# A change to a kernel

A Trainium2 kernel in Tile. Each change is traced through the code before it is run; then its result is given, and at the end why.

## The inputs

From the reference program:

~~~python
D_MODEL = 1024
BATCH = 1
SEQ = 1024
DEPTH = 2
DEC_BATCH = 8
DEC_SEQ = 16
PAST_LEN = 1024
CHUNK = 64
Q_BLOCK = 128
N_EVEN = (DEPTH + 1) // 2
N_ODD = DEPTH // 2
D_A = D_MODEL
D_B = D_MODEL
CONV_W = 31
HB_DK = 128
HB_HEADS = D_B // HB_DK
HB_DV = D_B // HB_HEADS
D_C = 2 * D_MODEL
HC_HEADS = 16
HC_DIM = D_C // HC_HEADS // 2
IN_EVEN = 3 * D_A + 4 * D_B
IN_ODD = 4 * D_C
ALPHA = (2.0 * DEPTH) ** 0.25
BETA = (8.0 * DEPTH) ** -0.25
EPS = 1e-5
kernel_name = "hybrid_stream_conv_hgrn2_diffattn_step"
_drawn_inputs = setup_inputs
def setup_inputs(seed: int = 0) -> dict:
    key = jax.random.key(seed)
    ks = jax.random.split(key, 24)
    nrm = jax.random.normal
    f32 = jnp.float32
    return {
        "x_prompt": nrm(ks[0], (BATCH, SEQ, D_MODEL), f32),
        "x_sample": nrm(ks[1], (DEC_BATCH, DEC_SEQ, D_MODEL), f32),
        "state_conv": 0.5 * nrm(ks[2], (N_EVEN, DEC_BATCH, CONV_W - 1, D_A), f32),
        "state_hgrn": 0.5 * nrm(ks[3], (N_EVEN, DEC_BATCH, HB_HEADS, HB_DK, HB_DV), f32),
        "cache_k": nrm(ks[4], (N_ODD, DEC_BATCH, PAST_LEN, HC_HEADS, 2 * HC_DIM), f32),
        "cache_v": nrm(ks[5], (N_ODD, DEC_BATCH, PAST_LEN, HC_HEADS, 2 * HC_DIM), f32),
        "w_in_even": nrm(ks[6], (N_EVEN, D_MODEL, IN_EVEN), f32) * D_MODEL ** -0.5,
        "w_out_even": nrm(ks[7], (N_EVEN, D_A + D_B, D_MODEL), f32) * (D_A + D_B) ** -0.5 * BETA,
        "conv_w": nrm(ks[8], (N_EVEN, CONV_W, D_A), f32) * CONV_W ** -0.5,
        "conv_b": 0.01 * nrm(ks[9], (N_EVEN, D_A), f32),
        "conv_ln_g": 1.0 + 0.02 * nrm(ks[10], (N_EVEN, D_A), f32),
        "conv_ln_b": 0.02 * nrm(ks[11], (N_EVEN, D_A), f32),
        "hgrn_lb_logits": nrm(ks[12], (N_EVEN, D_B), f32),
        "hgrn_norm_g": 1.0 + 0.02 * nrm(ks[13], (N_EVEN, HB_DV), f32),
        "w_in_odd": nrm(ks[14], (N_ODD, D_MODEL, IN_ODD), f32) * D_MODEL ** -0.5,
        "w_out_odd": nrm(ks[15], (N_ODD, D_C, D_MODEL), f32) * D_C ** -0.5 * BETA,
        "lam_q1": 0.1 * nrm(ks[16], (N_ODD, HC_DIM), f32),
        "lam_k1": 0.1 * nrm(ks[17], (N_ODD, HC_DIM), f32),
        "lam_q2": 0.1 * nrm(ks[18], (N_ODD, HC_DIM), f32),
        "lam_k2": 0.1 * nrm(ks[19], (N_ODD, HC_DIM), f32),
        "subln_g": 1.0 + 0.02 * nrm(ks[20], (N_ODD, 2 * HC_DIM), f32),
        "post_ln_g": 1.0 + 0.02 * nrm(ks[21], (DEPTH, D_MODEL), f32),
        "post_ln_b": 0.02 * nrm(ks[22], (DEPTH, D_MODEL), f32),
    }
def setup_inputs(seed=0):
    import zlib
    import numpy as np
    out = dict(_drawn_inputs(seed))
    spreads = {}
    factors = {'state_hgrn': 8.0,
     'conv_b': 8.0,
     'conv_ln_g': 28.996,
     'conv_ln_b': 25.907,
     'hgrn_norm_g': 23.623,
     'lam_q1': 3.073,
     'lam_q2': 3.058,
     'subln_g': 32.041}
    for name, (base, spread) in spreads.items():
        noise = np.random.default_rng([zlib.crc32(name.encode()), seed]).standard_normal(out[name].shape)
        drawn = base * np.exp(spread * noise) if base else spread * noise
        out[name] = __import__('jax').numpy.asarray(drawn.astype(out[name].dtype))
    for name, factor in factors.items():
        out[name] = (out[name] * factor).astype(out[name].dtype)
    return out
~~~

## The kernel

This version passes the check below. Parts that the changes do not touch are left out, as marked.

~~~python
import math
from contextlib import ExitStack
import concourse.bass as bass
import concourse.tile as tile
from concourse import mybir
from concourse._compat import with_exitstack
F32 = mybir.dt.float32
F32R = mybir.dt.float32r
AF = mybir.ActivationFunctionType
ALU = mybir.AluOpType
AX = mybir.AxisListType
PSUM = bass.MemoryType.PSUM
P = 128
D = 1024
KT = D // P
TP = 1024
NS = 8
SQ = 16
T = TP + NS * SQ
NT = T // P
G = 3
GW = T // G
CONVW = 31
HB = 8
HC = 16
# ... lines 26 to 29 left out
LAM_INIT = 0.8 - 0.6 * math.exp(-0.3 * 1)
NEG = -1.0e30
class Ctx:
    pass
def f32(ap):
    return ap.bitcast(F32)
def split(c, src, hi, lo, lo_eng=None):
    nc = c.nc
    nc.scalar.copy(hi, src)
    (lo_eng or nc.vector).tensor_tensor(lo, src, f32(hi), ALU.subtract)
class WStream:
    def __init__(self, c, raw_bufs=2, split_bufs=2):
        self.c, self.items, self.ahead = c, [], raw_bufs
        c.wraw = c.outer.enter_context(c.tc.tile_pool(name="wraw", bufs=raw_bufs))
        c.wsp = c.outer.enter_context(c.tc.tile_pool(name="wsp", bufs=split_bufs))
        self.raw, self.parts, self.pos = {}, {}, 0
    def add_cols(self, w, col, eng):
        self.items.append((w[:, col : col + P].rearrange("(k p) n -> p k n", p=P), eng))
    def add_rows(self, w, row, eng):
        self.items.append((w[row : row + P, :], eng))
    def add_half(self, w, k, n, eng):
        self.items.append(
            (w[k * P : (k + 2) * P, n * 512 : (n + 1) * 512].rearrange("(b p) e -> p b e", p=P), eng)
        )
    def _load(self, i):
        if i in self.raw or i >= len(self.items) or i < self.pos:
            return
        t = self.c.wraw.tile([P, D], F32, tag="raw", name="w_raw")
        src = self.items[i][0]
        dst = t if len(src.shape) == 2 else t.rearrange("p (k n) -> p k n", k=src.shape[1])
        self.c.nc.sync.dma_start(out=dst, in_=src)
        self.raw[i] = t
    def _split(self, i):
        if i in self.parts or i >= len(self.items):
            return
        self._load(i)
        t = self.raw.pop(i)
        hi = self.c.wsp.tile([P, D], F32R, tag="wh", name="w_hi")
        lo = self.c.wsp.tile([P, D], F32R, tag="wl", name="w_lo")
        split(self.c, t, hi, lo, self.items[i][1])
        self.parts[i] = (hi, lo)
# ... lines 71 to 73 left out
    def get(self):
        i = self.pos
        self._split(i)
        self._load(i + 1)
        self._split(i + 1)
        self.pos = i + 1
        for n in range(i + 2, i + 2 + self.ahead):
# ... lines 81 to 87 stand in the diff
        next(gens[i][0], None)
    for g, _ in gens:
        for _ in g:
            pass
def pri(c, gen, offset):
    while True:
        if offset:
            with c.tc.high_priority(offset):
                r = next(gen, gen)
        else:
            r = next(gen, gen)
# ... lines 99 to 104 stand in the diff
            inst.ins, c.marks[-c.pace].ins.name,
            mybir.DependencyInfo(mybir.DependencyClass.NoSync, mybir.DependencyReason.DATA), reason="pace",
        )
def dense(c, w, g):
    nc = c.nc
    wh, wl = w
    ps = c.pdn.tile([P, GW], F32, tag="dn", name="dn")
    xh, xl = c.xh[g], c.xl[g]
    for k in range(KT):
        kk = slice(k * P, (k + 1) * P)
# ... lines 115 to 118 left out
        nc.tensor.matmul(ps, lhsT=wl[:, kk], rhs=xh[:, k, :], start=False, stop=(k == KT - 1))
    return ps
def transpose_x(c, src, i):
    nc = c.nc
    g, o = divmod(i, G)
    for half in range(2):
        ps = c.ptr.tile([P, 4, P], F32, tag="tr", name="xT_ps")
# ... lines 126 to 132 left out
def alloc_x(c, pool):
    c.xh = [pool.tile([P, KT, GW], F32R, name=f"xh{g}") for g in range(G)]
    c.xl = [pool.tile([P, KT, GW], F32R, name=f"xl{g}") for g in range(G)]
# ... lines 136 to 141 left out
def norm_rows(c, zt):
    nc = c.nc
    st = c.tsm.tile([P, 2, 6], F32, tag="lns", name="bn_st")
    for h in range(2):
        nc.vector.bn_stats(out=st[:, h, :], in_=zt[:, h * 512 : (h + 1) * 512])
    mv = c.tsm.tile([P, 2], F32, tag="lnm", name="bn_mv")
    nc.vector.bn_aggr(out=mv, in_=st)
    r = rstd_of(c, c.tsm, mv[:, 1:2], 1, "lnr")
    nc.vector.scalar_tensor_tensor(zt, zt, mv[:, 0:1], c.lng[:, 0, :], ALU.subtract, ALU.mult)
    nc.vector.scalar_tensor_tensor(zt, zt, r, c.lng[:, 1, :], ALU.mult, ALU.add)
def branch_a(c, j, a):
    nc = c.nc
    u = c.tu.tile([P, 30 + TP + NS * 46], F32, tag="u", name="u")
    c.u[j] = u
    us = u[:, 30 + TP :].rearrange("p (s r) -> p s r", r=46)
# ... lines 157 to 161 left out
    wg = c.ws.get()
    sg = []
    for g in range(G):
        pg = dense(c, wg, g)
        s = c.tg.tile([P, GW], F32, tag="sg", name="sg")
        nc.scalar.activation(s, pg, AF.Sigmoid)
        sg.append(s)
        yield
    ps = c.ptr.tile([P, 2, 120], F32, tag="tr", name="st_ps")
# ... lines 171 to 173 left out
    wa = c.ws.get()
    for g in range(G):
        pa = dense(c, wa, g)
        n = GW if g < 2 else TP - 2 * GW
        nc.vector.tensor_tensor(u[:, 30 + g * GW : 30 + g * GW + n], pa[:, :n], sg[g][:, :n], ALU.mult)
        if g == 2:
            nc.vector.tensor_tensor(
                us[:, :, 30:46],
                pa[:, n:].rearrange("p (s r) -> p s r", r=SQ),
                sg[g][:, n:].rearrange("p (s r) -> p s r", r=SQ),
                ALU.mult,
            )
        yield
def conv_branch(c, j, a):
    nc = c.nc
    u = c.u.pop(j)
    us = u[:, 30 + TP :].rearrange("p (s r) -> p s r", r=46)
    cv = c.tcv.tile([P, T], F32, tag="cv", name="cv")
    cs = cv[:, TP:].rearrange("p (s r) -> p s r", r=SQ)
    for k in range(CONVW):
        wk = c.vec[:, j, k : k + 1]
        if k == 0:
            nc.vector.tensor_scalar(cv[:, :TP], u[:, 0:TP], wk, c.vec[:, j, 31:32], ALU.mult, ALU.add)
            nc.vector.tensor_scalar(cs, us[:, :, 0:SQ], wk, c.vec[:, j, 31:32], ALU.mult, ALU.add)
        else:
            nc.vector.scalar_tensor_tensor(cv[:, :TP], u[:, k : k + TP], wk, cv[:, :TP], ALU.mult, ALU.add)
            nc.vector.scalar_tensor_tensor(cs, us[:, :, k : k + SQ], wk, cs, ALU.mult, ALU.add)
        if k == 3:
            ps = c.ptr.tile([P, 3, P], F32, tag="tr", name="cb_ps")
            cc = c.tst.tile([P, 2, 120], F32, tag="cc", name="cc")
            nc.gpsimd.tensor_copy(cc.rearrange("p b (s r) -> p (b s) r", r=30), us[:, :, 16:46])
            nc.tensor.transpose(out=ps[:30, 2, :], in_=u[:, TP : TP + 30], identity=c.ident)
# ... lines 206 to 226 left out
def branch_b(c, j, a):
# ... lines 228 to 253 left out
    for g in range(G):
        ps = dense(c, w, g)
        vt = c.tg.tile([P, GW], F32, tag="vt", name="vt")
# ... lines 257 to 277 left out
def hgrn_head(c, j, a):
# ... lines 279 to 283 left out
    for g in range(G):
# ... lines 285 to 288 left out
        def level(idx, qq):
            for ch in range(3):
                for b in range(4):
                    t0 = ch * P + 32 * b
# ... lines 293 to 302 left out
        for i in range(7):
            L = 1 << i
            if L <= 16:
                level(i + 1, q)
            elif L == 32:
                for ch in range(prompt):
                    for b in (0, 2):
                        t0 = ch * P + 32 * b
# ... lines 311 to 317 left out
            else:
                for ch in range(prompt):
                    t0 = ch * P
# ... lines 321 to 324 left out
            nb = n // (2 * L)
# ... lines 326 to 372 left out
            po = c.pos.tile([P, P], F32, tag="os", name="o_ps")
# ... lines 374 to 377 left out
            pst = c.pos.tile([P, P], F32, tag="os", name="s_ps")
# ... lines 379 to 387 left out
            po = c.pos.tile([P, P], F32, tag="os", name="os_ps")
# ... lines 389 to 406 left out
                ps = c.pos.tile([P, 2, P], F32, tag="os", name="sn_ps")
# ... lines 408 to 428 left out
        c.late.append(lambda g=g, o=o, z=z: hgrn_out(c, j, g, o, z))
        yield
def hgrn_out(c, j, g, o, z):
    nc = c.nc
    pt = c.ptr.tile([P, 3, P], F32, tag="tr", name="oT_ps")
    for ch in range(3):
        nc.tensor.transpose(out=pt[:, ch, :], in_=o[:, ch, :], identity=c.ident)
    ob = c.to.tile([P, GW], F32, tag="obT", name="obT")
    nc.vector.scalar_tensor_tensor(ob, pt.rearrange("p c t -> p (c t)"), c.hng, z, ALU.mult, ALU.mult)
    nc.gpsimd.dma_start(out=c.m_d[g][D + j * P : D + (j + 1) * P, :], in_=ob)
# ... lines 439 to 442 left out
def channel_stat(c, out, src, func, **kw):
    nc = c.nc
    for g in range(G):
        sl = slice(g * GW, (g + 1) * GW)
        ps = c.pos.tile([P, GW], F32, tag="os", name="stat_ps")
        nc.tensor.matmul(ps, lhsT=c.ones_d, rhs=src[:, sl], start=True, stop=True)
        nc.scalar.activation(out[:, sl], ps, func, **kw)
def conv_norm(c):
# ... lines 451 to 453 left out
    yield
    for j in range(KT):
# ... lines 456 to 464 left out
        yield
# ... lines 466 to 468 left out
    for j in range(KT):
# ... lines 470 to 473 left out
        yield
def branch_a_out(c, j, a):
    nc = c.nc
    w = c.ws.get()
    gj, bj = c.vec[:, j, 32:33], c.vec[:, j, 33:34]
    for g in range(G):
        cn = c.tf.tile([P, GW], F32, tag="f", name="cn")
        nc.sync.dma_start(out=cn, in_=c.conv_d[j][:, g * GW : (g + 1) * GW])
        ps = dense(c, w, g)
        z = c.tz.tile([P, GW], F32, tag="z", name="za")
        silu_psum(c, z, ps)
        s = c.tk.tile([P, GW], F32, tag="k", name="cs")
# ... lines 486 to 490 left out
        yield
def load_m(c, g, k, w=GW):
    m = c.tm.tile([P, GW], F32, tag="m", name="m")
    c.nc.sync.dma_start(out=m[:, :w], in_=c.m_d[g][k * P : (k + 1) * P, :w])
    return m
def split_m(c, m):
    mh = c.tm.tile([P, GW], F32R, tag="mh", name="mh")
    ml = c.tm.tile([P, GW], F32R, tag="ml", name="ml")
    split(c, m, mh, ml)
    return mh, ml
def out_even(c, a):
    nc = c.nc
    order = [(g, k) for g in range(G) for k in EVEN_K]
    ms = {}
    def stage(i):
        if i < len(order) and i not in ms:
            ms[i] = load_m(c, *order[i])
    parts = {}
    stage(0)
    stage(1)
    for i, (g, k) in enumerate(order):
        first, last = k == EVEN_K[0], k == EVEN_K[-1]
        if first:
            acc = [[c.pac.tile([P, 512], F32, tag=f"ac{t}{n}", name="acc") for n in range(2)] for t in range(3)]
        for n in (i, i + 1):
            if n < len(order) and n not in parts:
                stage(n)
                parts[n] = split_m(c, ms.pop(n))
        stage(i + 2)
        mh, ml = parts.pop(i)
        wh, wl = c.ws.get()
        for t in range(3):
            tt = slice(t * P, (t + 1) * P)
            for n in range(2):
                sl = slice(n * 512, (n + 1) * 512)
                ps = acc[t][n]
                nc.tensor.matmul(ps, lhsT=mh[:, tt], rhs=wh[:, sl], start=first, stop=False)
                nc.tensor.matmul(ps, lhsT=mh[:, tt], rhs=wl[:, sl], start=False, stop=False)
                nc.tensor.matmul(ps, lhsT=ml[:, tt], rhs=wh[:, sl], start=False, stop=last)
        if not last:
# ... lines 531 to 537 stand in the diff
                sl = slice(n * 512, (n + 1) * 512)
                nc.vector.scalar_tensor_tensor(zt[:, sl], xr[:, sl], ALPHA, acc[t][n], ALU.mult, ALU.add)
            norm_rows(c, zt)
            nc.sync.dma_start(out=c.x1_d[ti], in_=zt)
            transpose_x(c, zt, ti)
EVEN_K = list(range(KT, 2 * KT)) + list(range(KT))
def even_layer(c, a):
    nc, tc = c.nc, c.tc
    with ExitStack() as es:
        pool = lambda name, bufs, **kw: es.enter_context(tc.tile_pool(name=name, bufs=bufs, reuse_waits="tile", **kw))
        alloc_x(c, pool("xin", 1))
        c.pdn, c.ptr = pool("pdn", 2, space=PSUM), pool("ptr", 2, space=PSUM)
        with tc.tile_pool(name="xld", bufs=3, reuse_waits="tile") as xld:
            xts = []
            for i in range(NT):
                if i == 3:
                    c.ws.prime()
                xt = xld.tile([P, D], F32, tag="xt", name="xt")
                nc.sync.dma_start(out=xt, in_=c.x_rows(i))
                transpose_x(c, xt, i)
        c.plev, c.pos = pool("plev", 1, space=PSUM), pool("pos", 2, space=PSUM)
        cst = pool("cst0", 1)
        c.csum = cst.tile([P, T], F32, name="csum")
        c.vec = cst.tile([P, KT, 36], F32, name="vec")
# ... lines 562 to 573 left out
        nc.gpsimd.memset(c.ones_d, 1.0 / D)
        for t in c.att + c.att_s:
            nc.gpsimd.memset(t, 0.0)
        with tc.tile_pool(name="vr", bufs=1, side="right", reuse_waits="tile") as vp:
            vr = vp.tile([36, D], F32, name="vr")
            nc.sync.dma_start(out=vr[0:31, :], in_=a.conv_w[0])
            for i, v in enumerate((a.conv_b, a.conv_ln_g, a.conv_ln_b, a.hgrn_lb_logits)):
                nc.sync.dma_start(out=vr[31 + i : 32 + i, :], in_=v)
            nc.sync.dma_start(out=vr[35:36, 0:P], in_=a.hgrn_norm_g)
            vps = c.ptr.tile([P, KT, 36], F32, tag="tr", name="vec_ps")
            for j in range(KT):
                n = 36 if j == 0 else 35
                nc.tensor.transpose(out=vps[:, j, :n], in_=vr[:n, j * P : (j + 1) * P], identity=c.ident[:n, :n])
# ... lines 587 to 590 left out
        mx, ex, sm = (cst.tile([P, HB], F32, name=n) for n in ("mx", "ex", "sm"))
# ... lines 592 to 594 left out
        nc.vector.reciprocal(sm, ex)
        nc.vector.tensor_tensor(ex, ex, sm, ALU.mult)
# ... lines 597 to 605 left out
        for j in range(HB):
            weave((branch_b(c, j, a), 12), (pri(c, conv_branch(c, j, a), int(OPT["conv_pri"])), 31), (flusher(c), 4))
            if j + 2 < KT:
                weave((pri(c, hgrn_head(c, j, a), int(OPT["lev_pri"])), HGRN_STEPS), (branch_a(c, j + 2, a), 6))
            elif j == HB - 2:
                run(hgrn_head(c, j, a))
        gates = (x for j in range(KT) for x in branch_a_out(c, j, a))
        weave((pri(c, hgrn_head(c, HB - 1, a), int(OPT["lev_pri"])), HGRN_STEPS), (conv_norm(c), 17))
# ... lines 614 to 616 left out
    alloc_x(c, c.x1T.enter_context(tc.tile_pool(name="x1T", bufs=1, reuse_waits="tile")))
    with ExitStack() as es:
        pool = lambda name, bufs, **kw: es.enter_context(tc.tile_pool(name=name, bufs=bufs, reuse_waits="tile", **kw))
        c.tm, c.tz2, c.tsm = pool("tm", 3), pool("tz2", 2), pool("tsm", 3)
        c.lng = pool("lngp", 1).tile([P, 2, D], F32, name="lng")
        nc.gpsimd.dma_start(out=c.lng[:, 0, :], in_=a.post_ln_g[0].partition_broadcast(P))
        nc.gpsimd.dma_start(out=c.lng[:, 1, :], in_=a.post_ln_b[0].partition_broadcast(P))
        c.pac, c.ptr = pool("pac", 1, space=PSUM), pool("ptr", 2, space=PSUM)
        out_even(c, a)
def run(g):
    for _ in g:
        pass
def head_of(c, h):
    return c.heads.setdefault(h, Ctx())
def odd_keys(c, h, a):
    nc = c.nc
    hd = head_of(c, h)
    hd.ks = ks = [c.tqk.tile([P, TP], F32R, tag="ks", name="ks") for _ in range(2)]
    hd.kl = kl = c.tqk2.tile([P, TP], F32R, tag="kl", name="kl")
    w = c.ws.get()
    for g in range(G):
        ps = dense(c, w, g)
        n = GW if g < 2 else TP - 2 * GW
        sl = slice(g * GW, g * GW + n)
# ... lines 641 to 653 left out
        nb = 3 if g < 2 else 2
# ... lines 655 to 660 left out
def odd_values(c, h, a):
# ... lines 662 to 665 left out
    for g in range(G):
        ps = dense(c, w, g)
        vt = c.tst.tile([P, GW], F32, tag="kt", name="vt")
# ... lines 669 to 677 left out
def odd_queries(c, h, a):
# ... lines 679 to 682 left out
    for g in range(G):
        ps = dense(c, w, g)
        n = GW if g < 2 else TP - 2 * GW
        sl = slice(g * GW, g * GW + n)
# ... lines 687 to 697 left out
def odd_order():
    if OPT["ord"] == "qkv":
        first = [("q", 0), ("k", 0), ("v", 0), ("q", 1)]
        steps = [[("k", h + 1), ("v", h + 1), ("q", h + 2)] for h in range(HC)]
    elif OPT["ord"] == "kqv":
        first = [("k", 0), ("q", 0), ("v", 0), ("k", 1)]
        steps = [[("q", h + 1), ("v", h + 1), ("k", h + 2)] for h in range(HC)]
    else:
        first = [("k", 0), ("v", 0), ("q", 0)]
        steps = [[("k", h + 1), ("v", h + 1), ("q", h + 1)] for h in range(HC)]
    return first, [[x for x in s if x[1] < HC] for s in steps]
# ... lines 709 to 713 left out
def prompt_attention(c, h, a):
# ... lines 715 to 720 left out
    def scores(qb):
# ... lines 722 to 726 left out
        both = c.psc.tile([P, 2, 512], F32, tag="sc", name="sc") if nh == 1 and OPT["both"] else None
        for m in range(2):
            r = slice(64 * m, 64 * m + 64)
            if nh == 1 and OPT["small"]:
                sc = c.ptr.tile([P, 512], F32, tag="tr", name="sc1").unsqueeze(1)
            else:
                sc = c.psc.tile([P, 2, 512], F32, tag="sc", name="sc") if both is None else both[:, m : m + 1, :]
# ... lines 734 to 742 left out
            if both is None:
                nc.vector.memset(sc[0:64, nh - 1, w - 64 : w], NEG)
                nc.vector.tensor_reduce(nm[:, m : m + 1], sc[:, :nh, :w], AX.XY, ALU.max, negate=True)
            elif m == 1:
                nc.vector.memset(both[0:64, :, w - 64 : w], NEG)
                nc.vector.tensor_reduce(nm, both[:, :, :w], AX.X, ALU.max, negate=True)
            ps.append(sc)
        for m in range(2):
            p = c.tp.tile([P, TP], F32, tag="p", name="p")
# ... lines 752 to 756 left out
        cc = c.tsm.tile([P, 1], F32, tag="cc", name="cc")
# ... lines 758 to 762 left out
    acc = {}
    def turn(qb, k0, p):
        kn = min(4, qb + 1 - k0)
        pt = c.ptr.tile([P, 4, P], F32, tag="tr", name="pT_ps")
        for b in range(kn):
            nc.tensor.transpose(out=pt[:, b, :], in_=p[:, (k0 + b) * P : (k0 + b + 1) * P], identity=c.ident)
        pts = c.tpt.tile([P, 4, P], F32, tag="pt", name="pt")
        (nc.scalar.copy if k0 == 0 else nc.vector.tensor_copy)(pts[:, :kn, :], pt[:, :kn, :])
        return lambda: values(qb, k0, kn, pts)
    def values(qb, k0, kn, pts):
        if k0 == 0:
            acc[qb] = c.ppv.tile([P, P], F32, tag="pv", name="pv")
        po = acc[qb]
        for b in range(kn):
            nc.tensor.matmul(po, lhsT=pts[:, b, :], rhs=v[:, k0 + b, :], start=(k0 + b == 0), stop=(k0 + b == qb))
        if k0 + kn == qb + 1:
            acc.pop(qb)
            nc.scalar.copy(ob[:, qb, :], po)
            sq = c.to.tile([P, P], F32, tag="sq", name="sq")
            nc.scalar.activation(sq, ob[:, qb, :], AF.Square, accum_out=ss[:, qb : qb + 1])
    la = int(OPT["la"])
    ready, due = {}, []
    for qb in range(TP // P + la):
        if qb < TP // P:
            ready[qb] = scores(qb)
            yield
        if qb == 3:
            flush(c)
        if qb >= la:
            p = ready.pop(qb - la)
            for k0 in range(0, qb - la + 1, 4):
                due.append(turn(qb - la, k0, p))
                if len(due) > int(OPT["lag"]):
                    due.pop(0)()
                yield
    for f in due:
        f()
    rl = c.tsm.tile([P, 8], F32, tag="rl", name="rl")
# ... lines 801 to 806 left out
    nc.gpsimd.tensor_tensor(ob, ob, ss.unsqueeze(2).broadcast_to([P, 8, P]), ALU.mult)
    c.late.append(lambda: attention_out(c, h, ob))
    yield
def attention_out(c, h, ob):
    nc = c.nc
    for half in range(2):
        pt = c.ptr.tile([P, 4, P], F32, tag="tr", name="oT_ps")
# ... lines 814 to 818 left out
def odd_gate(c, h, a):
    nc = c.nc
    w = c.ws.get()
    for g in range(G):
        n = GW if g < 2 else TP - 2 * GW
        o = c.tg.tile([P, GW], F32, tag="o", name="o")
        nc.sync.dma_start(out=o[:, :n], in_=c.o_d[h][:, g * GW : g * GW + n])
        ps = dense(c, w, g)
        s = c.tg.tile([P, GW], F32, tag="sg", name="sg")
# ... lines 828 to 834 stand in the diff
class Decode:
    N = 4 * NS
    def __init__(self, c, a, pool):
        self.c, self.a = c, a
        nc = c.nc
        self.qbd = pool("qbd", 1).tile([P, 4, NS, 4, SQ], F32, name="qbd")
# ... lines 841 to 850 stand in the diff
        kn = self.dg.tile([P, 4, NS * SQ], F32, tag="kn", name="kn")
        qt = self.dg.tile([P, 4, NS * SQ], F32, tag="qt", name="qt")
        for h in range(4):
            r = slice(32 * h, 32 * h + 32)
            nc.sync.dma_start(out=kn[r, :, :], in_=c.ks_d[4 * q + h].rearrange("(b p) t -> p b t", p=32))
            nc.sync.dma_start(out=qt[r, :, :], in_=c.qs_d[4 * q + h].rearrange("(b p) t -> p b t", p=32))
        self.ops[q] = kn, qt
    def spread(self, q):
        qt = self.ops[q][1]
        for h in range(4):
            r = slice(32 * h, 32 * h + 32)
            self.c.nc.gpsimd.tensor_copy(self.qbd[r, :, :, h, :], qt[r, :, :].rearrange("p b (s t) -> p b s t", t=SQ))
    def load_k(self, upto):
        while self.nk < min(upto, 2 * self.N):
# ... lines 865 to 874 left out
    def load_v(self, upto):
        while self.nv < min(upto, 2 * self.N):
            n, half = divmod(self.nv, 2)
            q, s = divmod(n, NS)
            nc = self.c.nc
            vt = self.dv.tile([P, 4, 512], F32, tag="v", name="dv")
            nc.sync.dma_start(
                out=vt,
                in_=self.a.cache_v[0, s, half * 512 : (half + 1) * 512, 4 * q : 4 * q + 4, :].rearrange("(b k) h e -> k b (h e)", k=P),
            )
            self.vr[n, half] = vt
            if half:
                vn = self.vn[n] = self.dvn.tile([SQ, 512], F32, tag="vn", name="vn")
                nc.sync.dma_start(out=vn, in_=self.c.vs_d[q][s * SQ : (s + 1) * SQ, :])
            self.nv += 1
    def scores(self, n, half):
        nc = self.c.nc
        q, s = divmod(n, NS)
        if half == 0:
            self.sc = self.psc.tile([P, 2, 512], F32, tag="sc", name="sc")
        kr = self.kr.pop((n, half))
# ... lines 896 to 906 left out
    def softmax(self, n):
# ... lines 908 to 910 left out
        sn = self.psm.tile([P, SQ], F32, tag="sm", name="sn")
        for b in range(2):
            for m in range(2):
                nc.tensor.matmul(
                    sn[64 * m : 64 * m + 64, :],
                    lhsT=self.qbd[:, 2 * m + b, s].rearrange("p h t -> p (h t)"),
                    rhs=kn[:, 2 * m + b, s * SQ : (s + 1) * SQ], start=(b == 0), stop=(b == 1),
                )
        nm = self.dsm.tile([P, 2], F32, tag="nm", name="dnm")
# ... lines 920 to 922 left out
        p = self.dp.tile([P, PAST + SQ], F32, tag="p", name="dp")
        l = self.dsm.tile([P, 2], F32, tag="l", name="dl")
        nc.scalar.activation(
            p[:, :PAST].rearrange("p (i n) -> p i n", i=2), self.sc, AF.Exp, bias=nm[:, 0:1], accum_out=l[:, 0:1]
        )
        nc.scalar.activation(p[:, PAST:], sn, AF.Exp, bias=nm[:, 0:1], accum_out=l[:, 1:2])
        nc.vector.tensor_tensor(l[:, 0:1], l[:, 0:1], l[:, 1:2], ALU.add)
        nc.vector.reciprocal(l[:, 0:1], l[:, 0:1])
# ... lines 931 to 945 stand in the diff
                out=pt[:kp, b, :], in_=p[:, (k0 + b) * P : (k0 + b) * P + kp], identity=self.c.ident
            )
        pts = self.dpt.tile([P, 4, 4, 2, SQ], F32, tag="pt", name="dpt")
# ... lines 949 to 962 stand in the diff
        c, nc = self.c, self.c.nc
        e = n % 2
        pr = self.psm.tile([P, P], F32, tag="sm", name="pr")
        nc.tensor.matmul(pr[64 * e : 64 * e + 64, :], lhsT=c.sel, rhs=self.pvs, start=True, stop=True)
        if e == 0:
            self.o = self.do.tile([P, P], F32, tag="o", name="do")
        o = self.o
        nc.scalar.copy(o[64 * e : 64 * e + 64, :], pr[64 * e : 64 * e + 64, :])
        if e == 0:
            return
        sq = self.do.tile([P, P], F32, tag="sq", name="dsq")
        ss = self.dsm.tile([P, 1], F32, tag="ss", name="dss")
        nc.scalar.activation(sq, o, AF.Square, accum_out=ss)
        nc.vector.tensor_scalar(ss, ss, 1.0 / P, EPS, ALU.mult, ALU.add)
        nc.gpsimd.tensor_tensor(ss, ss, c.mhalf[:, :1], ALU.pow)
        nc.vector.tensor_scalar(o, o, ss, None, ALU.mult)
    def store(self, n):
        c, nc = self.c, self.c.nc
        q, s = divmod(n, NS)
        if s % 2 == 0:
            return
        pt = self.ptr.tile([P, 2, 4, SQ], F32, tag="tr", name="doT_ps")
        nc.tensor.transpose(out=pt.rearrange("p s h t -> p (s h t)"), in_=self.o, identity=c.ident)
# ... lines 986 to 994 stand in the diff
        self.spread(0)
        self.load_k(3)
        self.load_v(2)
        for half in range(2):
            self.scores(0, half)
            self.load_k(4 + half)
        self.softmax(0)
        self.load_v(3)
        yield
        for n in range(self.N):
            nxt = n + 1 < self.N
            q = (n + 1) // NS
            if nxt and (n + 1) % NS == 0:
                self.spread(q)
            if nxt and (n + 2) % NS == 0 and n + 2 < self.N:
                self.group((n + 2) // NS)
            if nxt:
# ... lines 1012 to 1093 stand in the diff
    nc, tc = c.nc, c.tc
    cst = c.outer.enter_context(tc.tile_pool(name="cst1", bufs=1, side="right", reuse_waits="tile"))
    lq = cst.tile([P, 4, 64], F32, name="lq")
    for i, v in enumerate((a.lam_q1, a.lam_k1, a.lam_q2, a.lam_k2)):
        nc.gpsimd.dma_start(out=lq[:, i, :], in_=v[0].partition_broadcast(P))
    lp = cst.tile([P, 2, 64], F32, name="lp")
# ... lines 1100 to 1114 left out
    nc.sync.dma_start(out=c.sel, in_=a.const[:, 512:576])
    def pools(es):
        return lambda name, bufs, **kw: es.enter_context(tc.tile_pool(name=name, bufs=bufs, reuse_waits="tile", **kw))
    c.heads = {}
    with ExitStack() as es:
        pool = pools(es)
# ... lines 1121 to 1137 stand in the diff
        run(chain(proj[p](c, h, a) for p, h in first))
        for h in range(HC):
            n = 3 * len(steps[h])
            weave(
                (pri(c, prompt_attention(c, h, a), int(OPT["att_pri"])), ATT_STEPS),
                (chain([proj[p](c, i, a) for p, i in steps[h]]), n),
            )
        flush(c)
    c.pace = 0
    dec = Decode(
        c, a, lambda name, bufs, **kw: c.outer.enter_context(
            tc.tile_pool(name=name, bufs=bufs, side="right", reuse_waits="tile", **kw)
        )
    )
    it = pri(c, dec.steps(), int(OPT["dec_pri"]))
    def some(n):
        for _ in range(n):
            next(it, None)
            yield
    with ExitStack() as es:
        pool = pools(es)
# ... lines 1159 to 1174 stand in the diff
        c.pac = pool("pac", 1, space=PSUM)
        oo = out_odd(c, a)
        def first(n):
# ... lines 1178 to 1185 stand in the diff
    m = np.zeros((P, 640), np.float32)
    m[:, 0:128] = np.eye(P)
    s = np.arange(P)[:, None] % 32
    t = np.arange(32)[None, :]
    for lev in range(LEVELS):
        if lev == 0:
            ok = s == t
        else:
            L = 1 << (lev - 1)
# ... lines 1195 to 1204 left out
_INS = [
    "x_prompt", "x_sample", "state_conv", "state_hgrn", "cache_k", "cache_v", "w_in_even", "w_out_even",
    "conv_w", "conv_b", "conv_ln_g", "conv_ln_b", "hgrn_lb_logits", "hgrn_norm_g", "w_in_odd", "w_out_odd",
    "lam_q1", "lam_k1", "lam_q2", "lam_k2", "subln_g", "post_ln_g", "post_ln_b",
]
_OUTS = [
    ("y_prompt", (1, TP, D)), ("y_sample", (NS, SQ, D)), ("conv_prompt", (1, 1, CONVW - 1, D)),
    ("hgrn_prompt", (1, 1, HB, P, P)), ("k_prompt", (1, 1, TP, HC, P)), ("v_prompt", (1, 1, TP, HC, P)),
    ("conv_sample", (1, NS, CONVW - 1, D)), ("hgrn_sample", (1, NS, HB, P, P)),
    ("k_sample", (1, NS, SQ, HC, P)), ("v_sample", (1, NS, SQ, HC, P)),
]
@with_exitstack
def tile_trunk(ctx: ExitStack, tc: tile.TileContext, ap: dict):
# ... lines 1218 to 1223 left out
    a.w_in_odd, a.w_out_odd = ap["w_in_odd"][0], ap["w_out_odd"][0]
    xs = ap["x_sample"].rearrange("s t d -> (s t) d")
    c.x_rows = lambda i: ap["x_prompt"][0, i * P : (i + 1) * P, :] if i < TP // P else xs
    c.conv_d = [tc.dram_tile([P, T], F32, name=f"conv_d{j}") for j in range(KT)]
    c.x1_d = [tc.dram_tile([P, D], F32, name=f"x1_d{i}") for i in range(NT)]
    cp = ctx.enter_context(tc.tile_pool(name="const", bufs=1))
# ... lines 1230 to 1232 left out
    nc.gpsimd.memset(c.mhalf, -0.5)
    c.eps = cp.tile([P, 1], F32, name="eps")
    nc.gpsimd.memset(c.eps, EPS)
    dt = lambda name, shape: tc.dram_tile(shape, F32, name=name)
    c.ks_d = [dt(f"ks_d{h}", [P, P]) for h in range(HC)]
    c.qs_d = [dt(f"qs_d{h}", [P, P]) for h in range(HC)]
# ... lines 1239 to 1246 stand in the diff
        ws.add_cols(a.w_in_even, j * P, nc.gpsimd)
    for j in range(HB):
        for part in (4, 3, 5, 6):
            ws.add_cols(a.w_in_even, part * D + j * P, nc.gpsimd)
        if j + 2 < KT:
            ws.add_cols(a.w_in_even, D + (j + 2) * P, nc.gpsimd)
            ws.add_cols(a.w_in_even, (j + 2) * P, nc.gpsimd)
    for j in range(KT):
        ws.add_cols(a.w_in_even, 2 * D + j * P, nc.gpsimd)
    for g in range(G):
        for k in EVEN_K:
            ws.add_rows(a.w_out_even, k * P, nc.vector)
    first, steps = odd_order()
    for part, h in first + [x for s in steps for x in s]:
# ... lines 1261 to 1270 stand in the diff
    odd_layer(c, a)
def kernel(**inputs):
    import numpy as np
    import concourse.bacc as bacc
    from concourse.bass_utils import run_bass_kernel_spmd
    nc = bacc.Bacc("TRN2", target_bir_lowering=False, num_devices=1)
# ... lines 1277 to 1279 left out
    for name, x in host.items():
        arrays[f"in_{name}"] = x
        ap[name] = nc.dram_tensor(f"in_{name}", x.shape, mybir.dt.from_np(x.dtype), kind="ExternalInput").ap()
    for name, shape in _OUTS:
        ap[name] = nc.dram_tensor(f"out_{name}", shape, F32, kind="ExternalOutput").ap()
# ... lines 1285 to 1287 left out
    return tuple(res[f"out_{name}"] for name, _ in _OUTS)
~~~

## The check

Each version is built for the chip and then run in the instruction-level simulator with its race detector on. The run must end, and the outputs must be finite and agree with the reference within bounds. A version can fail by a data race, a semaphore race, a deadlock, NaN or inf, wrong values, a read of memory that it has not written, or a refusal by the build. The simulator fills memory that was never written with NaN and refuses most reads of bytes that still belong to an earlier tile. Tile gives a tile its slot at its first write; tiles of one tag take their slots in the order in which the code first writes them, while other ready work may be reordered; a deadlock over slots is found when the kernel is built. The race detector takes semaphore waits and drains, with what follows from them, as order. Queue order serves between TensorE's matmuls and transposes, except in the row-tile case below; on another engine it does not order a compute instruction's write after an earlier compute instruction's read, whatever the distance. It also counts as data races, when nothing orders them, two engines on one PSUM bank and 32-partition quadrant, reads included; two matmuls from different row tiles of one tiling mode into one bank and quadrant; and two Pool instructions in which different Q7 cores both read or both write the same 16 partitions, the cores being counted from each operand's start partition. A wait on an engine's compute instruction covers its earlier compute instructions. Most reads of SBUF or PSUM bytes last written under another tensor's name are refused, padding included.

## Change 1, to the kernel above

~~~diff
--- before.py
+++ after.py
@@ -81,7 +81,7 @@
             if len(self.raw) < self.ahead:
                 self._load(n)
         return self.parts.pop(i)
-OPT = dict(lag=2, small=0, mix=1, pace=0, ord="qkv", qsb=6, la=1, tp=6, tpt=4, att_pri=0, lev_pri=500, dec_pri=0, conv_pri=0, both=0)
+OPT = dict(dpt=3, tmh=17, dec2=16, odd_k=5, lag=2, small=0, mix=1, pace=0, ord="qkv", qsb=6, la=1, tp=6, tpt=4, att_pri=0, lev_pri=500, dec_pri=0, conv_pri=0, both=0)
 def weave(*gens):
     events = sorted(((k + 0.5) / n, i) for i, (_, n) in enumerate(gens) for k in range(n))
     for _, i in events:
@@ -99,6 +99,16 @@
         if r is gen:
             return
         yield
+class Banks:
+    def __init__(self, pool):
+        self.pool = pool
+    def tile(self, shape, dt, tag=None, name=None):
+        t = self.pool.tile([P, 512], dt, tag="bank", name=name)[:, : math.prod(shape[1:])]
+        if len(shape) == 3:
+            return t.rearrange("p (a b) -> p a b", a=shape[1])
+        if len(shape) == 4:
+            return t.rearrange("p (a b c) -> p a b c", a=shape[1], b=shape[2])
+        return t
 def hold_back(c, inst):
     if c.pace and len(c.marks) >= c.pace:
         c.tc.add_manual_dep(
@@ -531,7 +541,7 @@
             continue
         for t in range(3):
             ti = 3 * g + t
-            zt = c.tz2.tile([P, D], F32, tag="zt", name="zt")
+            zt = c.tz2.tile([P, D], F32, tag="zt", name="zt", bufs=3)
             xr = c.tz2.tile([P, D], F32, tag="xr", name="xr")
             nc.sync.dma_start(out=xr, in_=c.x_rows(ti))
             for n in range(2):
@@ -828,7 +838,7 @@
         nc.scalar.activation(s, ps, AF.Tanh, scale=0.5)
         nc.vector.scalar_tensor_tensor(s, s, 1.0, ps, ALU.add, ALU.mult)
         if g == 2:
-            nc.gpsimd.dma_start(out=c.zs_d[h], in_=s[:, n:])
+            nc.gpsimd.dma_start(out=c.zs_d[h // 4][:, h % 4, :], in_=s[:, n:])
         nc.vector.tensor_tensor(o[:, :n], o[:, :n], s[:, :n], ALU.mult)
         nc.gpsimd.dma_start(out=c.m_d[g][h * P : (h + 1) * P, :n], in_=o[:, :n])
         yield
@@ -841,10 +851,11 @@
         nc.gpsimd.memset(self.qbd.rearrange("p b s h t -> p (b s h t)"), 0.0)
         self.dg, self.dk, self.dkt, self.dv = pool("dg", 1), pool("dk", 3), pool("dkt", 2), pool("dv", 3)
         self.dvn = pool("dvn", 2)
-        self.dp, self.dpt, self.do, self.dsm = pool("dp", 2), pool("dpt", 2), pool("do", 1), pool("dsm", 2)
-        self.psc, self.psm = pool("psc2", 1, space=PSUM), pool("psm", 2, space=PSUM)
-        self.ptr = pool("ptr2", 1, space=PSUM)
+        self.dp, self.dpt, self.do, self.dsm = pool("dp", 2), pool("dpt", int(OPT["dpt"])), pool("do", 1), pool("dsm", 2)
+        self.psc = pool("psc2", 1, space=PSUM)
+        self.psm = self.ptr = Banks(pool("dmix", 3, space=PSUM))
         self.kr, self.vr, self.p, self.ops, self.pv, self.vn = {}, {}, {}, {}, {}, {}
+        self.due = []
         self.nk = self.nv = 0
     def group(self, q):
         c, nc = self.c, self.c.nc
@@ -931,15 +942,11 @@
         nc.vector.tensor_tensor(l[:, 0:1], l[:, 0:1], c.coef, ALU.mult)
         nc.vector.tensor_scalar(p, p, l[:, 0:1], None, ALU.mult)
         self.p[n] = p
-    def values(self, n, part):
+    def turn(self, n, part):
         nc = self.c.nc
-        p = self.p[n]
-        if part == 0:
-            self.pv[n] = self.psm.tile([P, P], F32, tag="sm", name="dpv")
-        pv = self.pv[n]
+        p = self.p[n] if part < 2 else self.p.pop(n)
         k0 = 4 * part
         nb, kp = (4, P) if part < 2 else (1, SQ)
-        vt = self.vr.pop((n, part)) if part < 2 else self.vn.pop(n).unsqueeze(1)
         pt = self.ptr.tile([P, 4, P], F32, tag="tr", name="dpT_ps")
         for b in range(nb):
             nc.tensor.transpose(
@@ -949,14 +956,25 @@
         for m in range(2):
             src = pt[:kp, :nb, 64 * m : 64 * m + 64].rearrange("p b (h t) -> p b h t", t=SQ)
             (nc.vector.tensor_copy if m else nc.scalar.copy)(pts[:kp, :nb, :, m, :], src)
+        self.due.append(lambda: self.values(n, part, pts))
+    def pay(self):
+        self.due.pop(0)()
+    def values(self, n, part, pts):
+        nc = self.c.nc
+        if part == 0:
+            self.pv[n] = self.psm.tile([P, P], F32, tag="sm", name="dpv")
+        pv = self.pv[n]
+        nb, kp = (4, P) if part < 2 else (1, SQ)
+        vt = self.vr.pop((n, part)) if part < 2 else self.vn.pop(n).unsqueeze(1)
         for b in range(nb):
             for h in range(4):
                 nc.tensor.matmul(
                     pv[32 * h : 32 * h + 32, :], lhsT=pts[:kp, b, h].rearrange("p m t -> p (m t)"),
-                    rhs=vt[:kp, b, h * P : (h + 1) * P], start=(k0 + b == 0), stop=(part == 2),
+                    rhs=vt[:kp, b, h * P : (h + 1) * P], start=(part == 0 and b == 0), stop=(part == 2),
                 )
-        if part == 2:
-            self.p.pop(n)
+        if part < 2:
+            self.load_v(2 * n + 4 + part)
+        else:
             self.pvs = self.do.tile([P, P], F32, tag="pvs", name="pvs")
             nc.scalar.copy(self.pvs, self.pv.pop(n))
     def join(self, n):
@@ -986,9 +1004,7 @@
         os = self.do.tile([P, 4, 2, SQ], F32, tag="os", name="os")
         nc.scalar.mul(os, pt.rearrange("p s h t -> p h s t"), c.subg)
         t0 = (s - 1) * SQ
-        nc.gpsimd.dma_start(
-            out=c.os_d[q].rearrange("h p t -> p h t")[:, :, t0 : t0 + 2 * SQ], in_=os.rearrange("p h s t -> p h (s t)")
-        )
+        nc.gpsimd.dma_start(out=c.os_d[q][:, :, t0 : t0 + 2 * SQ], in_=os.rearrange("p h s t -> p h (s t)"))
     STEPS = 6
     def steps(self):
         self.group(0)
@@ -1012,82 +1028,98 @@
                 self.scores(n + 1, 0)
                 self.load_k(2 * n + 6)
             yield
-            self.values(n, 0)
-            self.load_v(2 * n + 4)
+            self.turn(n, 0)
             if n:
-                self.join(n - 1)
+                self.pay()
             yield
             if nxt:
                 self.scores(n + 1, 1)
                 self.load_k(2 * n + 7)
             yield
-            self.values(n, 1)
-            self.load_v(2 * n + 5)
+            self.turn(n, 1)
+            self.pay()
+            if n:
+                self.join(n - 1)
             yield
             if nxt:
                 self.softmax(n + 1)
+            yield
+            self.turn(n, 2)
+            self.pay()
             if n:
                 self.store(n - 1)
             yield
-            self.values(n, 2)
-            yield
+        self.pay()
         self.join(n)
         self.store(n)
         yield
+def odd_passes():
+    p = [(g, n, [3 * g, 3 * g + 1, 3 * g + 2][: 3 if g < 2 else 2 + n]) for g in range(G) for n in range(2)]
+    return p + [(2, 0, [8])]
+OUT_STEPS = 7 * KT
 def out_odd(c, a):
     nc = c.nc
-    order = [(g, n, k) for g in range(G) for n in range(2) for k in range(2 * KT)]
-    ms, parts = {}, {}
-    def stage(i):
-        if i < len(order) and i not in ms:
-            g, n, k = order[i]
-            if g == 2:
-                c.before_last_group()
-            w = GW if g < 2 else TP - 2 * GW
-            m = ms[i] = load_m(c, g, k, w)
-            if g == 2:
-                os = c.tm.tile([P, P], F32, tag="os", name="os")
-                zs = c.tm.tile([P, P], F32, tag="zs", name="zs")
-                nc.sync.dma_start(out=os, in_=c.os_d[k // 4][k % 4])
-                nc.sync.dma_start(out=zs, in_=c.zs_d[k])
-                nc.gpsimd.tensor_tensor(m[:, w:], os, zs, ALU.mult)
-    def prep(i):
-        if i < len(order) and i not in parts:
-            stage(i)
-            parts[i] = split_m(c, ms.pop(i))
-    for i, (g, n, k) in enumerate(order):
+    order = [(*p, k) for p in odd_passes() for k in range(2 * KT)]
+    ms, parts, zts = {}, {}, {}
+    def load(g, k):
+        if (g, k) in ms or (g, k) in parts:
+            return
+        ms[g, k] = load_m(c, g, k, GW if g < 2 else TP - 2 * GW)
+    def prep(g, k):
+        if (g, k) in parts:
+            return
+        load(g, k)
+        m = ms.pop((g, k))
+        w = GW if g < 2 else TP - 2 * GW
+        mh = c.tmh.tile([P, GW], F32R, tag="mh", name="mh")
+        ml = c.tmh.tile([P, GW], F32R, tag="ml", name="ml")
+        split(c, m[:, :w], mh[:, :w], ml[:, :w])
+        parts[g, k] = mh, ml
+    def prep_streams(q):
+        os = c.tm.tile([P, 4, P], F32, tag="os", name="os_in", bufs=1)
+        zs = c.tm.tile([P, 4, P], F32, tag="zs", name="zs_in", bufs=1)
+        nc.sync.dma_start(out=os, in_=c.os_d[q])
+        nc.sync.dma_start(out=zs, in_=c.zs_d[q])
+        nc.vector.tensor_tensor(os, os, zs, ALU.mult)
+        for i in range(4):
+            mh, ml = parts[2, 4 * q + i]
+            split(c, os[:, i, :], mh[:, 2 * P :], ml[:, 2 * P :])
+    for i, (g, n, tiles, k) in enumerate(order):
         sl = slice(n * 512, (n + 1) * 512)
         if k == 0:
-            acc = [c.pac.tile([P, 512], F32, tag=f"ac{t}", name="acc") for t in range(3)]
-            if n == 0:
-                zts = [c.tz2.tile([P, D], F32, tag=f"zt{t}", name="zt") for t in range(3)]
-        last_group = g == 2 and i + 2 >= len(order)
+            acc = {t: c.pac.tile([P, 512], F32, tag=f"ac{t % 3}", name="acc") for t in tiles}
+            for t in tiles:
+                if t not in zts:
+                    zts[t] = c.tz2.tile([P, D], F32, tag=f"zt{t % 3}", name="zt")
         for x in (i, i + 1):
-            if order[min(x, len(order) - 1)][0] < 2 or g == 2:
-                prep(x)
-        if i + 2 < len(order) and (order[i + 2][0] < 2 or g == 2):
-            stage(i + 2)
+            if x < len(order):
+                prep(order[x][0], order[x][3])
+        if i + 2 < len(order):
+            load(order[i + 2][0], order[i + 2][3])
+        if g == 2 and 8 in tiles and n == 1 and k % 4 == 0:
+            prep_streams(k // 4)
         if k % 2 == 0:
             wh2, wl2 = c.ws.get()
         wh, wl = (x[:, (k % 2) * 512 : (k % 2 + 1) * 512] for x in (wh2, wl2))
-        mh, ml = parts.pop(i)
-        for t in range(3):
-            tt = slice(t * P, (t + 1) * P)
+        mh, ml = parts[g, k]
+        if (n == 1 and g < 2) or tiles == [8]:
+            parts.pop((g, k))
+        for t in tiles:
+            tt = slice((t % 3) * P, (t % 3 + 1) * P)
             ps = acc[t]
             nc.tensor.matmul(ps, lhsT=mh[:, tt], rhs=wh, start=(k == 0), stop=False)
             nc.tensor.matmul(ps, lhsT=mh[:, tt], rhs=wl, start=False, stop=False)
             nc.tensor.matmul(ps, lhsT=ml[:, tt], rhs=wh, start=False, stop=(k == 2 * KT - 1))
         if k == 2 * KT - 1:
-            for t in range(3):
-                ti = 3 * g + t
+            for t in tiles:
                 zt = zts[t]
                 xr = c.tz2.tile([P, 512], F32, tag="xr", name="xr")
-                nc.sync.dma_start(out=xr, in_=c.x1_d[ti][:, sl])
+                nc.sync.dma_start(out=xr, in_=c.x1_d[t][:, sl])
                 nc.vector.scalar_tensor_tensor(zt[:, sl], xr, ALPHA, acc[t], ALU.mult, ALU.add)
-                if n == 1:
-                    norm_rows(c, zt)
-                    out = a.y_prompt[0, ti * P : (ti + 1) * P, :] if ti < 8 else a.y_sample.rearrange("s t d -> (s t) d")
-                    nc.gpsimd.dma_start(out=out, in_=zt)
+                if (n == 1 and t < 8) or tiles == [8]:
+                    norm_rows(c, zts.pop(t))
+                    out = a.y_prompt[0, t * P : (t + 1) * P, :] if t < 8 else a.y_sample.rearrange("s t d -> (s t) d")
+                    nc.sync.dma_start(out=out, in_=zt)
         if k % 2:
             yield
 def odd_layer(c, a):
@@ -1121,17 +1153,7 @@
         c.tqk, c.tqk2, c.tv, c.tst = pool("tqk", 4), pool("tqk2", 2), pool("tv", 2), pool("tst", 2)
         c.tp, c.tpt, c.to, c.tsm = pool("tp", int(OPT["tp"])), pool("tpt", int(OPT["tpt"])), pool("to", 1), pool("tsm", 2)
         c.psc = pool("psc", 2, space=PSUM)
-        if OPT["mix"]:
-            mix = pool("mix", 4, space=PSUM)
-            class Mix:
-                def tile(self, shape, dt, tag=None, name=None):
-                    n = math.prod(shape[1:])
-                    t = mix.tile([P, 512], dt, tag="mix", name=name)[:, :n]
-                    return t.rearrange("p (a b) -> p a b", a=shape[1]) if len(shape) == 3 else t
-            c.pdn = c.ptr = c.ppv = Mix()
-        else:
-            c.pdn = pool("pdn", 2, space=PSUM)
-            c.ptr, c.ppv = pool("ptr", 1, space=PSUM), pool("ppv", 1, space=PSUM)
+        c.pdn = c.ptr = c.ppv = Banks(pool("mix", 4, space=PSUM))
         c.pace = int(OPT["pace"])
         proj = {"q": odd_queries, "k": odd_keys, "v": odd_values}
         first, steps = odd_order()
@@ -1159,16 +1181,12 @@
         c.tg = pool("tg", 3)
         c.pdn = pool("pdn", 2, space=PSUM)
         gates = (x for h in range(HC) for x in odd_gate(c, h, a))
-        n = 16 * dec.STEPS
+        n = int(OPT["dec2"]) * dec.STEPS
         weave((gates, 3 * HC), (some(n), n))
     c.x1T.close()
-    def before_last_group():
-        for _ in it:
-            pass
-    c.before_last_group = before_last_group
     with ExitStack() as es:
         pool = pools(es)
-        c.tm, c.tz2, c.tsm = pool("tm", 3), pool("tz2", 1), pool("tsm", 2)
+        c.tm, c.tmh, c.tz2, c.tsm = pool("tm", 3), pool("tmh", int(OPT["tmh"])), pool("tz2", 1), pool("tsm", 2)
         c.lng = pool("lngp", 1).tile([P, 2, D], F32, name="lng")
         nc.gpsimd.dma_start(out=c.lng[:, 0, :], in_=a.post_ln_g[1].partition_broadcast(P))
         nc.gpsimd.dma_start(out=c.lng[:, 1, :], in_=a.post_ln_b[1].partition_broadcast(P))
@@ -1178,8 +1196,9 @@
             for _ in range(n):
                 next(oo)
                 yield
-        n = 16 * dec.STEPS
-        weave((first(31), 31), (some(n), n))
+        n = (dec.N - int(OPT["dec2"])) * dec.STEPS + 2
+        with_dec = 5 * KT + int(OPT["odd_k"])
+        weave((first(with_dec), with_dec), (some(n), n))
         run(oo)
 def consts_np():
     import numpy as np
@@ -1239,8 +1258,8 @@
     c.vs_d = [dt(f"vs_d{q}", [P, 512]) for q in range(4)]
     c.o_d = [dt(f"o_d{h}", [P, TP]) for h in range(HC)]
     c.m_d = [dt(f"m_d{g}", [2 * D, GW]) for g in range(G)]
-    c.zs_d = [dt(f"zs_d{h}", [P, P]) for h in range(HC)]
-    c.os_d = [dt(f"os_d{q}", [4, P, P]) for q in range(4)]
+    c.zs_d = [dt(f"zs_d{q}", [P, 4, P]) for q in range(4)]
+    c.os_d = [dt(f"os_d{q}", [P, 4, P]) for q in range(4)]
     ws = c.ws = WStream(c)
     for j in range(2):
         ws.add_cols(a.w_in_even, D + j * P, nc.gpsimd)
@@ -1261,10 +1280,9 @@
         ws.add_cols(a.w_in_odd, {"q": 0, "k": 2 * D, "v": 4 * D}[part] + h * P, nc.vector)
     for h in range(HC):
         ws.add_cols(a.w_in_odd, 6 * D + h * P, nc.vector)
-    for g in range(G):
-        for n in range(2):
-            for k in range(0, 2 * KT, 2):
-                ws.add_half(a.w_out_odd, k, n, nc.vector)
+    for _, n, _ in odd_passes():
+        for k in range(0, 2 * KT, 2):
+            ws.add_half(a.w_out_odd, k, n, nc.vector)
     c.k_eng = nc.vector
     c.pace, c.marks = 0, []
     even_layer(c, a)
~~~

### Trace

1. The hunks in order.
- `OPT` gains `dpt=3, tmh=17, dec2=16, odd_k=5`.
- New class `Banks`: one PSUM tag "bank" per pool, sliced to shape.
- `out_even`: tag "zt" gets `bufs=3`.
- `odd_gate`: the stream part of `s` goes to `zs_d[h // 4][:, h % 4, :]`.
- `Decode.__init__`: `dpt` has 3 slots, and `psm` and `ptr` become one `Banks` of 3 banks.
- `values` is split into `turn`, `pay` and `values`; `load_v` moves inside.
- `store` writes `os_d[q]` as [P, 4, P].
- `steps` is reordered.
- `out_odd` has seven passes, keeps `parts` across them, and adds `prep_streams`.
- `Mix` becomes `Banks`; `before_last_group` goes; the weave counts, DRAM shapes and weight list change.

2. `Banks.tile`. [P, 4, P] takes 512 columns. [P, 2, 4, SQ] takes 128 columns and is split with a=2, b=4. [P, SQ] takes 16. Every tile is one whole 2 KiB bank. In the prompt stage the shapes have two or three dims, as `Mix` served. The shape code agrees.

3. PSUM count. `psc2` is [P, 2, 512] fp32, 2 banks, and `dmix` is 3. With `pdn` 2 in the gate stage the total is 7. With `pac` (ac0, ac1, ac2) it is 8, which the Trainium skill's PSUM page gives as the whole.

4. Can the three shared banks lock? Tiles of iteration n in first-write order: pt(n,0), pt(n,1), pv[n], pr(n-1), sn(n+1), pt(n,2), pt of store(n-1), pt(n+1,0), with any in `scores`, whose body is left out. Only pv[n] lives long, until the copy in `values(n, 2)`. Meanwhile `pr` is freed by a scalar copy, `sn` by reads in `softmax`, each pt of `turn` by the copies into `pts`, and the pt of `store` by the scalar `mul` into `os`. A strictly rotating allocator would put pt(n,2) on pv[n]'s slot, a cycle. Slots come from a free pool, however, so two banks stay available to pass around. pv[n] also starts after `values(n - 1, 2)` has been traced, so two pv tiles never need to coexist. No cycle follows.

5. `due` by hand. n=0: turn(0,0); turn(0,1), pay gives values(0,0); turn(0,2), pay gives values(0,1). n=1: turn(1,0), pay gives values(0,2). n=31 ends with one closure, paid after the loop. At most two `pts` are live, against 3 slots. n and part are function arguments, so each closure holds its own.

6. V tiles, tag "v". If `dv` has 3 slots, could a load precede its release? Initially indices 0, 1, 2 are loaded. `values(n, 0)` reads index 2n, then `load_v(2n+4)` brings index 2n+3 into that slot. `values(n, 1)` reads 2n+1, then index 2n+4 follows. The read is always traced first. `vn[n+2]` arrives with index 2n+5, in values(n+1,0); vn[n] was last read in values(n,2), one pay earlier. Two slots suffice.

7. `p`, `pvs` and `o`. `softmax(n + 1)` makes the second live p; p[n] is last read in turn(n,2), before softmax(n+2). values(n-1,2) writes `pvs` in the second step, join(n-1) reads it in the fourth, and the next writer is in iteration n+1. An even join allocates `o`, the odd join fills its other half, and the odd store transposes it before the next even join. The order holds.

8. Accumulation. `start=(part == 0 and b == 0)` equals the old k0+b==0. The four h outputs begin at partitions 0, 32, 64 and 96, one quadrant each, and the skill's PSUM page clears bits per bank and written quadrant. No head clears another's.

9. Does decode finish before its results are read? One yield, 32 × 6, and one more make 194. The first weave takes 96, the second 16·6+2 = 98: total 194, so the last `next` passes join(31) and store(31).

10. `prep_streams` inside the weave. out_odd has 7 passes × 8 yields = 56; `with_dec` is 45. Pass 5 starts at index 40. q=0 and q=1 are needed at indices 40 and 42, q=2 at 44, q=3 at 46. At 40, event 40.5/45 = 0.9 leaves 88 of 98 steps traced, 184 overall; os_d[0] is complete after n=8 and os_d[1] after n=16. os_d[2] needs store(23), in iteration 24, by step 1+25·6 = 151. Index 46 lies outside the weave, when all 194 are traced. Every `os_d` read has its writers traced before it, and Tile can order the DMAs.

11. Passes: (0,0), (0,1), (1,0), (1,1) with three tiles, (2,0,[6,7]), (2,1,[6,7,8]), (2,0,[8]). `parts` for g<2 are popped at n=1; for g=2 only at [8]. At (0,1,15) the live keys are (0,15) and the new (1,0). At most 16 keys of one group are held, against 17 slots. At (2,1,0) all sixteen keys of g=2 are present, so `parts[2, 4q+i]` exists; in the last pass `prep` and `load` return early. No reload or missing key arises.

12. Columns. For g=2, w = 256: `load_m` writes :256, `split` reads :256, and mh, ml receive :256. Passes 4 and 5 use 0:256 for tiles 6 and 7. Tile 8 uses 256:384, written by `prep_streams` at k%4==0 before the matmuls of those four k. Is anything unwritten read? None of these matmuls does. `os` and `zs` are each fully loaded, and the product is in place on VectorE in SBUF.

13. `zts`. Tile 8 gets columns 512: in pass 5, is not normalised there because t<8 fails, and gets :512 in pass 6. Then `tiles == [8]` normalises both halves. Tiles 6 and 7 complete at n=1. Each `ac` tag is rewritten after the VectorE read of its predecessor.

14. Weights: 7 passes × 8 `add_half` against one `get` per even k, 56 each, in the same order of n and k. Agreed.

15. DRAM layouts: `zs_d[h//4][:, h%4, :]` is [P, P] for s[:, 256:384]. The `os_d` slice is [P, 4, 32] for [P, 4, (2·16)]. Writer and reader both put head in the middle dim.

16. SBUF. tmh costs 17·2·1536 = 52224 bytes; tm 8704, tz2 14336, lng 8192: 83456 plus small statistics. The passing gate stage already held 73728 + 9216 = 82944 beside the decode pools. So the new peak is about 512 bytes plus statistics above that, plus 2048 for dpt. The sizes in `load_k` and some constants are left out, so the total cannot be formed; the growth is near 3 KiB. `out_even` grows 4 KiB without decode buffers. A refusal is possible but not shown.

17. Weighing. The riskiest new access is the `os_d[2]` read at step 44 while decode is still being woven; the count of step 10 closes it. The three-bank sharing closes through the free pool. What remains open is SBUF space and the `bufs=` keyword on `tile`. The forecast is a pass.

Verdict before the run: it passes the check (chance of passing: 82 in 100).

### Result

The version passed the check.

## Why change 1 passed

A near version produced NaN or inf:

~~~text
NonfiniteError: os_d3_145 has 16384 nan elements, 25%
~~~

From that version to this one:

~~~diff
--- before.py
+++ after.py
@@ -1197,5 +1197,5 @@
                 next(oo)
                 yield
-        n = (dec.N - int(OPT["dec2"])) * dec.STEPS + 1
+        n = (dec.N - int(OPT["dec2"])) * dec.STEPS + 2
         with_dec = 5 * KT + int(OPT["odd_k"])
         weave((first(with_dec), with_dec), (some(n), n))
~~~

The place most easily broken is the hand count of decode steps. `steps` yields once before its loop, six times in each of 32 iterations (193), and only then runs `self.pay()`, `self.join(n)`, `self.store(n)`. A 194th `next` is therefore needed. The gate weave takes 16 · 6 = 96. The line `n = (dec.N - int(OPT["dec2"])) * dec.STEPS + 2` gives 98, and the total is 194. `before_last_group`, which drained the iterator, is gone, so nothing else runs the tail.

The near version has `+ 1`, a total of 193, and stops at the last loop yield. `store(31)` is never traced. It would write `c.os_d[q][:, :, t0 : t0 + 2 * SQ]` with q = 3 and t0 = 96: 128 · 4 · 32 = 16384 elements of 65536, which is exactly the 25% in the message for `os_d3_145`. That `prep_streams(3)` then reads those columns follows from the code.

The rule comes from the code and the simulator's NaN fill: an unadvanced generator issues no instructions, so Tile has no writer to order. In the passing version `prep_streams(2)` falls at pair 44, after 97 of the 98 steps, and `prep_streams(3)` at pair 46, after the weave has drained.

The trace in hindsight. The forecast was right. Step 9 decided it, with 1 + 32 · 6 + 1 = 194 against 96 + 98; step 10 added that each `os_d` group is written in trace order before its read. Step 4 leaned on the free-pool reading of slot allocation, and step 16 on sizes that are left out. The pass settles the doubts left open there: the shared three banks do not deadlock, SBUF holds the new pools, and `bufs=` on `tile` is accepted. It settles nothing about a chip, which was not run.

To carry over. When a change replaces a full drain of a work generator by a counted number of `next` calls, count the yields including the code after the loop, and compare the sum over all weaves with it before the first read of what the tail stores.
